# A change to a kernel

A Trainium2 kernel in raw Bass. Each change is traced through the code before it is run; then its result is given, and at the end why.

## The inputs

From the reference program:

~~~python
D_MODEL = 1024
BATCH = 1
SEQ = 128
DEPTH = 1
DEC_BATCH = 1
DEC_SEQ = 512
PAST_LEN = 256
GRID_W = 64
N_HEADS = 8
KV_HEADS = 2
Q_PER_KV = N_HEADS // KV_HEADS
HEAD_DIM = 64
ATTN_WIDTH = N_HEADS * HEAD_DIM
KV_WIDTH = KV_HEADS * HEAD_DIM
Q_BLOCK = 128
ROPE_THETA = 10000.0
ROPE_PAIRS = HEAD_DIM // 4
R_HEADS = 8
R_HEAD_DIM = 64
R_WIDTH = R_HEADS * R_HEAD_DIM
DECAY_RANK = 64
ICLR_RANK = 64
GATE_RANK = 128
R_IN_WIDTH = 3 * R_WIDTH + DECAY_RANK + ICLR_RANK + GATE_RANK
IN_WIDTH = ATTN_WIDTH + 2 * KV_WIDTH + R_IN_WIDTH + 2 * D_MODEL
D_FF = 2816
N_MOD = 6
NORM_EPS = 1e-6
GN_EPS = 64e-5
DECAY_OFFSET = 0.5
kernel_name = "hybrid_dit_attn_rwkv7_prefix_step"
~~~

The reference program's inputs, by name, type and shape:

~~~text
x_prompt: float32 [1, 128, 1024]
x_sample: float32 [1, 512, 1024]
cache_k: float32 [1, 1, 2, 256, 64]
cache_v: float32 [1, 1, 2, 256, 64]
state_rwkv: float32 [1, 1, 2, 8, 64, 64]
c: float32 [1, 1024]
c_ctx: float32 [1024]
w_ada: float32 [1, 1024, 6144]
b_ada: float32 [1, 6144]
norm1_g: float32 [1, 1024]
w_in: float32 [1, 1024, 4608]
q_norm_g: float32 [1, 64]
k_norm_g: float32 [1, 64]
rwkv_conv: float32 [1, 3, 1792]
rwkv_w0: float32 [1, 2, 512]
rwkv_w2: float32 [1, 2, 64, 512]
rwkv_a0: float32 [1, 2, 512]
rwkv_a2: float32 [1, 2, 64, 512]
rwkv_g2: float32 [1, 128, 512]
rwkv_k_k: float32 [1, 512]
rwkv_k_a: float32 [1, 512]
rwkv_r_k: float32 [1, 8, 64]
rwkv_ln_g: float32 [1, 512]
rwkv_ln_b: float32 [1, 512]
w_attn_br: float32 [1, 512, 1024]
w_rwkv_br: float32 [1, 512, 1024]
w_out: float32 [1, 1024, 1024]
norm2_g: float32 [1, 1024]
ffn_up: float32 [1, 1024, 5632]
ffn_conv: float32 [1, 3, 5632]
ffn_down: float32 [1, 2816, 1024]
final_norm_g: float32 [1024]
~~~

## The kernel

This version passes the check below. Parts that the changes do not touch are left out, as marked.

~~~python
from contextlib import ExitStack
import numpy as np
import concourse.bass as bass
from concourse import mybir
ALU = mybir.AluOpType
ACT = mybir.ActivationFunctionType
F32 = mybir.dt.float32
F32R = mybir.dt.float32r
I32 = mybir.dt.int32
AX = mybir.AxisListType.X
ds = bass.ds
P = 128
# ... lines 13 to 15 left out
LAT, CTX = 512, 128
# ... lines 17 to 29 left out
LEVELS = (2, 4, 8, 16)
CH = 64
QK = 2 * 2 * 768 + 2 * 4 * LAT
QA = QK + 2 * P + 7 * 2 * 192
NC = T // CH
NG = 5
# ... lines 36 to 40 left out
    at, n = {}, 0
# ... lines 42 to 44 left out
        at[name] = n
        n += w
    return at, n
def const_columns():
    at, n = {}, 0
    for name, w in (("ident", P), ("sel", 2), ("blk", P), ("rot", P), ("i64", CH), ("mar", 4 * CH), ("near", 2 * CH),
                    ("lev", len(LEVELS) * 2 * CH), ("last", 2 * CH), ("reset", T), ("cos", LAT), ("sin", LAT),
                    ("heads", 8)):
        at[name] = n
        n += w
    return at, n
def constants():
    at, n = const_columns()
# ... lines 58 to 73 left out
    put("i64", np.concatenate([np.eye(CH)] * 2))
    r, c = i[:, None] % CH, np.arange(CH)[None, :]
    put("mar", np.stack([np.stack([r < c, r <= c], 1), np.stack([r > c, r >= c], 1)], 1) * 1.0)
    put("near", np.stack([(r // 2 == c // 2) & (r < c), (r // 2 == c // 2) & (r > c)], 1) * 1.0)
    def half(a, m):
        return a % (2 * m) >= m
    lev = []
    for m in LEVELS:
        same = r // (2 * m) == c // (2 * m)
        lev.append(np.stack([same & half(r, m) & ~half(c, m), same & ~half(r, m) & half(c, m)], 1))
    put("lev", np.stack(lev, 1) * 1.0)
    put("last", np.stack([~half(r, 32) & half(c, 32), half(r, 32) & ~half(c, 32)], 1) * 1.0)
    put("reset", np.broadcast_to((np.arange(T) % CH != 0) * 1.0, (P, T)))
    f32 = np.float32
    row = np.repeat(np.arange(LAT // 64), 64).astype(f32)
# ... lines 89 to 94 left out
class Steps:
# ... lines 96 to 103 left out
    def last(self, ins):
        self.need(self.do(ins))
    def enter(self, i, per):
        self.before, self.per = self.n + 0, per
# ... lines 108 to 112 left out
def build(nc, io):
# ... lines 114 to 128 left out
    def sb(name, shape, dt=F32):
        n = 4 * int(np.prod(shape[1:]))
        t = nc.alloc_sbuf_tensor_at(name, shape, dt, offset=spot[0])
        spot[0] += (n + 31) // 32 * 32
        assert spot[0] <= top, (name, spot[0])
        return t
    def sem(name):
        return ctx.enter_context(nc.semaphore(name))
    ps = ctx.enter_context(nc.psum_tensor("ps", [P, 8, 512], F32))
    psf = ps[:, :, :].rearrange("p b n -> p (b n)")
    def bank(b, n=512, off=0):
        return psf[:, b * 512 + off:b * 512 + off + n]
# ... lines 141 to 158 left out
    whi, wlo = zip(*[[sb(f"{name}{s}", [P, WEL], F32R) for name in ("whi", "wlo")] for s in range(2)])
# ... lines 160 to 188 left out
    def attention_inputs(at, name):
# ... lines 190 to 192 left out
        k, q0, q1, kc, v = (qa[:, a:b] for a, b in zip(edges, edges[1:]))
# ... lines 194 to 211 left out
    pt = [sb(f"pt{s}", [P, 6, LAT]) for s in range(2)]
    cdiag = [pt[s][:, 4, :].rearrange("p (t n) -> p t n", t=4) for s in range(2)]
    rden = pt[1][:, 3, :]
    nmax = sb("nmax", [P, 40])
    den, lnd, nlse = (sb(name, [P, 32]) for name in ("den", "log_den", "neg_lse"))
    lse_hi = sb("lse_hi", [P, 32], F32R)
    lse_cols = sb("lse_columns", [P, 4, 64])
    early_tb = spot[0]
    spot[0] = raw_at
    q2f = [sb(f"q_and_lse{s}", [P, 4, LAT]) for s in range(2)]
    assert spot[0] == ring_at
    q2 = [q[:, :, :].bitcast(F32R) for q in q2f]
    aout = raw[0][:, :].rearrange("p (j n) -> p j n", j=4)
    assert early_tb + 24 * T <= qa_used_at
    spot[0] = h_end
    ar0 = sb("ar0", [P, 2, NC, 2, CH])
    ksum = [sb(f"ksum{s}", [P, T]) for s in range(2)]
    late_tb = spot[0]
    assert late_tb <= qa_at
    spot[0] = qa_at
    uc = [sb(f"uc{s}", [P, 3, T]) for s in range(2)]
    kt = [sb(f"kt{s}", [P, 2, T]) for s in range(2)]
    last_tb = spot[0]
    spot[0] += 4 * T
    bt = [sb(f"bt{s}", [P, 2, T]) for s in range(2)]
    ecs = [sb(f"ecs{s}", [P, 2, 3 * NC]) for s in range(2)]
    ex = [sb(f"ex{s}", [P, 2 * 3 * NC]) for s in range(2)]
    kfc = [sb(f"kfc{s}", [P, 2]) for s in range(2)]
    ar = [ar0, sb("ar1", [P, 2, NC, 2, CH])]
    hpw = [sb(f"hpw{s}", [P, 4 * P]) for s in range(2)]
# ... lines 242 to 247 stand in the diff
        out = []
        for j in range(9):
            if it:
                spot[0] = early_tb + 4 * T * j if j < 6 else last_tb if j == 8 else late_tb + (4 * ESIZE + 31) // 32 * 32 * (j - 6)
            elif j == 0:
                spot[0] = after_ring
            out.append(sb(f"tb{it}_{j}", [P, ESIZE if j in (6, 7) else T]))
            assert it or spot[0] <= norm_end
        return out
    tbs = [temporaries(it) for it in range(2)]
    spot[0] = ring_at
    akm, abm, bkt, rm = ([[], []] for _ in range(4))
    for g in (1, 0):
        for name, made in (("akm", akm), ("abm", abm), ("bkt", bkt)):
            for s in range(2):
                made[s].insert(0, sb(f"{name}{s}_{g}", [P, 2, 2, 2, CH]))
        if g:
            tm = [sb(f"tm{s}", [P, 2, 2, CH]) for s in range(2)]
# ... lines 266 to 277 stand in the diff
    spot[0] = ring_half
    ep = [[ysum[s][:, :, :].rearrange("p t n -> p (t n)")] + [sb(f"ep{s}_{j}", [P, T]) for j in range(1, 4)] for s in range(2)]
    spot[0] = qa_used_at
    bhi, blo = (sb(name, [P, 6, TP], F32R) for name in ("branch_hi", "branch_lo"))
    blo67 = [sb(f"branch_lo{k}", [P, TP], F32R) for k in (6, 7)]
    staged = [b[:, :].bitcast(F32) for b in blo67]
    gld_at = 8 * 18132
    assert spot[0] <= gld_at
    spot[0] = after_ring
    bhi67 = [sb(f"branch_hi{k}", [P, TP], F32R) for k in (6, 7)]
    bhi, blo = ([b[:, k, :] for k in range(6)] + [x[:, :] for x in more] for b, more in ((bhi, bhi67), (blo, blo67)))
    assert spot[0] <= after_ring + 2 * 2592
    spot[0] = gld_at
    gld = [sb(f"gld{s}", [P, 2, TP]) for s in range(2)]
    m1 = [sb(f"m1_{s}", [P, TP]) for s in range(2)]
    m2 = [sb(f"m2_{s}", [P, TP]) for s in range(2)]
    mhi = [sb(f"mhi{k}", [P, TP], F32R) for k in range(KD)]
    mlo = [sb(f"mlo{k}", [P, TP], F32R) for k in range(KD)]
    adl = [sb("adl0", [P, KD, 512])]
    adrow = [sb(f"adrow{s}", [P, 512]) for s in range(2)]
    assert spot[0] <= top, spot[0]
    spot[0] = norm_end
    x1 = sb("x1", [P, KD, TP])
    x1_end = spot[0]
    adl.append(sb("adl1", [P, KD, 512]))
    assert spot[0] <= gld_at
    spot[0] = x1_end
    h2hi = [sb(f"h2hi{k}", [P, TP], F32R) for k in range(KD)]
    h2lo = [sb(f"h2lo{k}", [P, TP], F32R) for k in range(KD)]
    af_at = spot[0]
# ... lines 308 to 329 left out
    i64 = cc("i64", CH)
    mar = cc("mar", 4 * CH).rearrange("p (d n) -> p d n", d=2)
    near = cc("near", 2 * CH).bitcast(I32).rearrange("p (d n) -> p d n", d=2)
    lev = cc("lev", len(LEVELS) * 2 * CH).bitcast(I32).rearrange("p (l d n) -> p l d n", l=len(LEVELS), d=2)
    last = cc("last", 2 * CH).bitcast(I32).rearrange("p (d n) -> p d n", d=2)
# ... lines 335 to 340 left out
        at = b * 512 + FLAT
# ... lines 342 to 346 left out
    def steps_of(ap, n=2):
        return ap.rearrange("p (d q n) -> p d q n", d=2, q=n)
# ... lines 349 to 377 left out
    rw_ld = [[sem(f"rwkv_loaded{it}_{s}") for s in range(2)] for it in range(2)]
# ... lines 379 to 381 left out
    pe_g = [sem(f"chunk_products{s}") for s in range(2)]
    dv_g = [sem(f"chunk_vector{s}") for s in range(2)]
    ac_g = [sem(f"chunk_scalar{s}") for s in range(2)]
    po_g = [sem(f"chunk_levels{s}") for s in range(2)]
# ... lines 386 to 409 left out
    LAGGED = ("P0", "U0", "S0", "Y0", "P1", "U1", "S1", "Y1")
    PE_ST = ["KB", "KA", "P0", "H1", "U0", "G1", "S0", "Y0", "H2", "G2", "P1", "H3", "U1", "G3", "S1", "Y1", "H4", "G4",
             "TR", "H5", "G5"]
    DV_ST = ["AB", "R0", "T0", "AK", "C1", "V1", "S0", "C2", "V2", "C3", "V3", "S1", "Y1", "C4", "V4", "V5"]
    AC_ST = ["P0", "H1", "U0", "H2", "P1", "H3", "U1", "Y1", "H4", "TR", "H5"]
    PO_ST = ["R0"]
    ADDED = (0, 3, 4)
    def in_order(names):
        for r in range(NG + 1):
            for name in names:
                g = r - (name in LAGGED)
                none = name == "S1" and g == NG - 1 or name == "Y1" and (
                    names is DV_ST and g not in ADDED or names is AC_ST and g in ADDED[1:])
                if 0 <= g < NG and not none:
# ... lines 424 to 427 left out
    for names in (PE_ST, DV_ST, AC_ST, PO_ST):
        COUNT[id(names)] = {stage: n + 1 for n, stage in enumerate(in_order(names))}
    def at_stage(names, it, g, name):
        count = COUNT[id(names)]
        return it * len(count) + count[g, name]
    def tile_of(g, d):
        return NT - 1 if g == 0 else g - 1 if d == 0 else NG - 1 - g
    def chunk_of(g, d, q):
        return 2 * tile_of(g, d) + (q if d == 0 else 1 - q)
# ... lines 437 to 439 left out
        at = 1024 * ((n + 1) % 3)
# ... lines 441 to 443 left out
    def columns_of(s, first, second, n=1):
        return ex[s][:, first:second + 1:second - first].unsqueeze(2).broadcast_to([P, 2, CH])
    @block.sync
    def _(sp):
# ... lines 448 to 470 left out
        for it in range(2):
            for s in range(2):
                sp.wait_ge(dv_g[s], at_stage(DV_ST, it, 0, "S1"))
# ... lines 474 to 526 left out
    def _(gp):
        phase_over(gp, 1)
        for kv in range(2):
            gp.dma_start(k2[:, kv, 512:768], ck_d[kv]).then_inc(cache_ld, 16)
        gp.dma_start(vo[:, 4:6, :, 64:128], cv_d.rearrange("p t (g n) -> p t g n", g=2)).then_inc(cache_ld, 16)
        for a in (0, 128):
            gp.memset(vo[:, :, :, a:a + 64].rearrange("p t g n -> p (t g) n"), 1.0).then_inc(ones_set, 1)
        for i in range(6):
            for s in range(2):
                gp.wait_ge(conv_done, 2 * i + s + 1)
                gp.dma_start(u_s[2 * i + s], uout[s][:, :]).then_inc(u_st[s], 16)
        gp.wait_ge(qst_done, 5)
        gp.dma_start(qa_s[:, 0:QK], qa_made[:, 0:QK]).then_inc(qa_st[0], 16)
        gp.dma_start(nk_d, qkv[:, 4, C0:C0 + CTX]).then_inc(kv_st, 16)
        gp.dma_start(nv_d, qkv[:, 5, C0:C0 + CTX]).then_inc(kv_st, 16)
        gp.dma_start(qc_s, qkv[:, 0:4, C0:C0 + CTX]).then_inc(qa_st[1], 16)
        gp.wait_ge(vt_copied, 1)
        gp.wait_ge(cache_ld, 48)
        gp.wait_ge(ones_set, 2)
        gp.dma_start(qa_s[:, QK:QA], qa_made[:, QK:QA]).then_inc(qa_st[1], 16)
        gp.wait_ge(kv_st, 32)
        gp.wait_ge(qa_st[0], 16)
        for s in range(2):
            gp.wait_ge(u_st[s], 16 * 6)
        gp.wait_ge(qa_st[1], 32)
        u_of = u_s.rearrange("(j h) p n -> h p j n", j=3)
        for s in range(2):
            gp.dma_start(hpw[s][:, :], hpw_d[s]).then_inc(rw_ld[0][s], 16)
            gp.dma_start(uc[s][:, :, :], u_of[s]).then_inc(rw_ld[0][s], 16)
        def presets(it, groups=range(NG)):
            for g, name, s in paired(PO_ST):
                if g not in groups:
                    continue
# ... lines 560 to 566 stand in the diff
                    gp.wait_ge(tile_done, 2 * BLK_BR)
                    presets(0, (0,))
                gp.wait_ge(tile_evac, 2 * i + s + 2 * (NBLK_U + NBLK_Q) + 3)
                gp.dma_start(gate_s[i, :, s, :], gout[s][:, :]).then_inc(g_st[s], 16)
        presets(0, range(1, NG))
        for s in range(2):
            gp.wait_ge(po_g[s], len(COUNT[id(PO_ST)]))
        for p in range(2):
            gp.memset(q2f[p][64:128], 0.0).then_inc(q2_zero, 1)
        gp.wait_ge(q2_zero, 2)
        for s in range(2):
            gp.wait_ge(g_st[s], 16 * NBLK_G)
        phase_over(gp, 2)
        phase_over(gp, 3)
        for s in range(2):
            gp.wait_ge(rw_st[s], 16)
            gp.dma_start(staged[s], br_s[s]).then_inc(b_ld[s], 16)
        for x in (bhi, blo):
            for k in range(4):
                for a, n in ((0, 1), (L0 + LAT, 1), (C0 + CTX, 2)):
                    gp.memset(x[k][:, a:a + n].bitcast(F32), 0.0).then_inc(pads_set, 1)
        gp.wait_ge(pads_set, 24)
        presets(1)
        gp.wait_ge(b_lo, 4)
        gp.wait_ge(pe_g[0], at_stage(PE_ST, 1, NG - 1, "Y1"))
        for f in range(KD):
            if f >= 2:
                gp.wait_ge(mf_done, f - 1)
            gp.dma_start(gld[f % 2][:, :, :], gate_s[f]).then_inc(gl_ld[f % 2], 16)
        gp.wait_ge(tile_done, 2 * BLK_OUT)
        gp.wait_ge(mf_done, KD)
# ... lines 598 to 600 left out
    def _(pe):
        def dense_tile(s, j, ks, xh, xl, outs, width, stop=True):
            for n, k in enumerate(ks):
                hi = whi[s][:, k * width + j * P:k * width + j * P + P]
                lo = wlo[s][:, k * width + j * P:k * width + j * P + P]
                first, last = n == 0, n == len(ks) - 1
                for w, x in ((hi, xl[n]), (lo, xh[n]), (hi, xh[n])):
                    for o, v in zip(outs, halves(x)):
                        mm = pe.matmul(o, w, v, start=first, stop=last and w is hi and x is xh[n])
                    first = False
# ... lines 611 to 620 left out
        def dense_first(b, rows, xh, xl):
            pe.wait_ge(lo_done, b + 1)
            pe.wait_ge(hi_done, b + 1)
            for k in range(KD):
                pe.wait_ge(h_done, rows + k + 1)
                for j in range(2):
                    hi = whi[b % 2][:, k * 256 + j * P:k * 256 + j * P + P]
                    lo = wlo[b % 2][:, k * 256 + j * P:k * 256 + j * P + P]
                    for q, (w, x) in enumerate(((hi, xl[k]), (lo, xh[k]), (hi, xh[k]))):
                        for o, v in zip(out_halves(2 * j), halves(x)):
# ... lines 631 to 642 left out
        def square_sum(x, outs, first, last):
            for o, v in zip(outs, halves(x)):
                mm = pe.matmul(o, onesr[:, :].bitcast(F32), v, start=first, stop=last)
# ... lines 646 to 682 left out
        def turn_v():
            pe.wait_ge(arot_used, 5)
            for t in range(NT):
                src = qkv[:, 5, (L0 + t * P if t < 4 else C0):(L0 + t * P if t < 4 else C0) + P]
                mm = pe.transpose(bank(7 - t // 4, P, P * (t % 4)), src, ident)
# ... lines 688 to 695 left out
        def chunk_stage(it, g, name, s):
            b0, b1, b2, b3 = range(4 * s, 4 * s + 4)
            half = [slice(64 * h, 64 * h + 64) for h in range(2)]
            q = int(name[1]) if name in LAGGED else None
            def dv(n, gg=g):
                pe.wait_ge(dv_g[s], at_stage(DV_ST, it, gg, n))
            def ac(n, gg=g):
                pe.wait_ge(ac_g[s], at_stage(AC_ST, it, gg, n))
            def tokens(d, q):
                c = chunk_of(g, d, q)
                return slice(CH * c, CH * c + CH)
            def state(n):
                return smid[s] if g == 0 else si[s][(2 * g - 2 + n) % 2]
            first = g == 0 and q == 0
            if name in ("KB", "KA"):
                if g == 0:
                    pe.wait_ge(dv_prep, 10 * it + 10)
                elif name == "KA":
                    dv("V5", g - 1)
                else:
                    ac("H5", g - 1)
                b, src = (b1, bt[s]) if name == "KB" else (b0, kt[s])
                for d in range(2):
                    for q in range(2):
                        for r in half:
                            mm = pe.matmul(bank(b, P, P * (2 * d + q))[r], src[r, d, tokens(d, q)],
                                           ar[s][r, d, chunk_of(g, d, q), :, :].rearrange("p a n -> p (a n)"),
                                           start=True, stop=True)
            elif name == "TR":
                if g > 0:
                    dv("S1", g - 1)
                else:
                    ac_turned(it, s)
                for d in range(2):
                    for q in range(2):
                        for n, src in enumerate((bt[s], kt[s])):
                            for r in half:
                                mm = pe.matmul(bank(b2, CH, CH * (4 * d + 2 * q + n))[r], src[r, d, tokens(d, q)], ident[r, r],
# ... lines 734 to 780 stand in the diff
                    out = bank(b2, CH, 2 * P + CH * d)
                    if not first:
                        for r in half:
                            pe.matmul(out[r], ident[r, r], state(q)[r, d, :], start=True, stop=False)
                    for r in half:
                        pe.matmul(out[r], bkt[s][g % 2][r, d, q, 1, :], vt64[s][r, chunk_of(g, d, q), :], start=first, stop=False)
                    for r in half:
# ... lines 788 to 798 stand in the diff
                    for r in half:
                        pe.matmul(out[r], vt64[s][r, c, :], akm[s][g % 2][r, d, q, 1, :], start=True, stop=False)
                    for r in half:
                        mm = pe.matmul(out[r], uw[s][r, d, :], abm[s][g % 2][r, d, q, 1, :], start=False, stop=first)
                    if not first:
                        for r in half:
                            mm = pe.matmul(out[r], state(q)[r, d, :], ar[s][r, d, c, 1, :], start=False, stop=True)
            mm.then_inc(pe_g[s], 1)
        def ac_turned(it, s):
            pe.wait_ge(vt_turned[s], it + 1)
        def turn_values(it, s):
            for c in range(NC):
                for h in range(2):
                    r = slice(64 * h, 64 * h + 64)
                    mm = pe.matmul(bank(4 * s + 2 if it else 4 + 2 * s, CH, CH * c)[r], uc[s][r, 2, CH * c:CH * c + CH], ident[r, r], start=True,
                                   stop=True)
            mm.then_inc(pe_vt[s], 1)
        def chunks(it):
            for s in range(2):
                if it:
                    turn_values(it, s)
                else:
                    pe.wait_ge(vt_turned[s], 1)
            for g, name, s in paired(PE_ST):
                if it == 0 and g == 0 and s == 0 and name in ("KB", "TR"):
                    pe.wait_ge(tile_evac, 2 * BLK_BR + (1 if name == "KB" else 2))
                chunk_stage(it, g, name, s)
            for j in range(4):
                for s in range(2):
                    if j == 0:
                        pe.wait_ge(dv_g[s], at_stage(DV_ST, it, NG - 1, "Y1"))
# ... lines 830 to 849 left out
        def prepare_product(it, n):
# ... lines 851 to 855 left out
            else:
# ... lines 857 to 860 left out
                rows = slice(64 * low, 64 * low + 64)
# ... lines 862 to 889 left out
        def row_scores(n):
# ... lines 891 to 894 left out
            for keys in (slice(0, 512), slice(512, 768)):
# ... lines 896 to 899 left out
        def lse_turn(half, b):
            pe.wait_ge(lse_done, half + 1)
# ... lines 902 to 904 left out
        def context_rows():
            for j in range(4):
                for p in range(2):
                    rows = slice(64 * p, 64 * p + 64)
# ... lines 909 to 923 left out
        def context_scores():
            for p in range(2):
                pe.wait_ge(diag_done, 1 + p)
                pe.matmul(bank(6 + p), onesr[:, :].bitcast(F32), cdiag[p].rearrange("p t n -> p (t n)"), start=True, stop=False)
                rows = slice(64 * p, 64 * p + 64)
# ... lines 929 to 1006 left out
        def out_first():
# ... lines 1008 to 1010 left out
            for k in range(KD):
# ... lines 1012 to 1016 left out
                for q, (w, x) in enumerate(((hi, mlo[k]), (lo, mhi[k]), (hi, mhi[k]))):
                    for o, v in zip(out_halves(0), halves(x)):
# ... lines 1019 to 1049 left out
        def down_unit(n, s, k, again=False):
# ... lines 1051 to 1054 left out
            for f in (2, 3, 0, 1) if k == 0 and not again else range(4):
# ... lines 1056 to 1062 left out
                for q, (w, x) in enumerate(((hi, xl), (lo, xh), (hi, xh))):
                    for o, v in zip(outs, halves(x, TP - 2)):
# ... lines 1065 to 1082 left out
    def _(ac):
# ... lines 1084 to 1090 left out
        def x_rsqrt():
            ac.wait_ge(sq_used, KD)
            st.last(ac.activation(rs[:, :], tile(4), ACT.Ln, scale=1.0 / D, bias=EPS))
# ... lines 1094 to 1104 left out
        def modulate(n, scale, shift_at, hi):
            for k in range(KD):
# ... lines 1107 to 1114 left out
                ac.activation(hi[k][:, :], hf[k % 2][:, :], ACT.Copy).then_inc(hh_done, 1)
        def split_hi(b, s):
            ac.activation(whi[s][:, :], raw[s][:, :], ACT.Copy).then_inc(hi_done, 1)
# ... lines 1118 to 1124 left out
        def mod_row(n):
            ac.wait_ge(ada_done, n + 1)
            ac.activation(modrow[:, n * 512:n * 512 + 512], bank(2 + n % 2), ACT.Copy).then_inc(row_done, 1)
# ... lines 1128 to 1141 left out
        def conv_evac(n, j, wcol, fr, fa, conv_k):
# ... lines 1143 to 1145 left out
            ac.activation(fr[j][:, :], tile(2 * j), ACT.Copy)
# ... lines 1147 to 1151 left out
        def q_rsqrt(i):
# ... lines 1153 to 1155 left out
            st.last(ac.activation(arn[i % 2][:, :], psf[:, 2048:2048 + TP], ACT.Ln, scale=1.0 / 64, bias=EPS))
            ac.activation(arn[i % 2][:, :], arn[i % 2][:, :], ACT.Exp, scale=-0.5).then_inc(arn_done, 1)
        def v_turned():
            ac.wait_ge(vt_done, 1)
            for t in range(NT):
                dst = vo[:, t if t < 4 else 6, :, 64:128]
                ins = ac.activation(dst, bank(7 - t // 4, P, P * (t % 4)).rearrange("p (g n) -> p g n", g=2), ACT.Copy)
            ins.then_inc(vt_copied, 1)
        for k in range(6):
# ... lines 1165 to 1168 left out
            ac.activation(qkv[:, k, :], tile(2 * (k % 2)), ACT.Copy).then_inc(tile_evac, 1)
# ... lines 1170 to 1200 left out
        def prep_tanh(it, e, j):
# ... lines 1202 to 1206 left out
            dst, bias = ((tbs[it][3], hw0), (tbs[it][4], ha0))[j]
            ac.activation(dst[:, :], product_of(it, 2 + 2 * e + j), ACT.Tanh, scale=0.5,
# ... lines 1209 to 1223 left out
        def values_turned(it):
            for s in range(2):
                ac.wait_ge(pe_vt[s], it + 1)
                at = 4 * s + 2 if it else 4 + 2 * s
                ac.activation(vt64[s][:, :, :].rearrange("p t n -> p (t n)"), bank(at, T), ACT.Copy).then_inc(vt_turned[s], 1)
# ... lines 1229 to 1250 left out
                        prep_tanh(0, t // 2 - 2, n)
                    key_factor(0, t // 2 - 2)
                elif 4 <= t < 12:
                    prep_decays(0, t // 2 - 2)
                elif t == 14:
                    ac.wait_ge(dv_prep, 10)
                    values_turned(0)
        def attention_hi(k):
            ac.activation(bhi[k][:, L0:L0 + LAT], aout[:, k, :], ACT.Copy)
            ac.activation(bhi[k][:, C0:C0 + CTX], qc[:, k, :], ACT.Copy).then_inc(b_hi, 1)
        def rwkv_hi(k, of):
            ac.activation(bhi[k], of, ACT.Copy).then_inc(b_hi, 1)
        def between_stages(g, name):
            if name in ("H2", "H4") and 1 <= g <= 3:
                k = 2 * g - 2 + (name == "H4")
                if k < 4:
                    attention_hi(k)
                else:
                    ac.wait_ge(b_ld[k - 4], 16)
                    rwkv_hi(k, staged[k - 4])
            if g == NG - 1 and name in ("U0", "U1"):
                q = int(name[1])
                if q == 0:
                    ac.wait_ge(w_ld[0], 8 * BLK_BR + 16)
                cols = slice(4 * P * 2 * q, 4 * P * 2 * q + 4 * P * 2)
                ac.activation(whi[0][:, cols], raw[0][:, cols], ACT.Copy).then_inc((half_hi, hi_done)[q], 1)
        def chunks(it):
            if it:
                values_turned(1)
            for g, name, s in paired(AC_ST):
# ... lines 1281 to 1290 stand in the diff
                    ins = ac.activation(ysum[s][:, NT - 1, :], bank(b3, P, P * place_of(g, 0)), ACT.Copy)
                else:
                    t0, t1 = sorted((tile_of(g, 0), tile_of(g, 1)))
                    ins = ac.activation(ysum[s][:, t0:t1 + 1:t1 - t0, :], bank(b3, 2 * P).rearrange("p (d n) -> p d n", d=2), ACT.Copy)
                ins.then_inc(ac_g[s], 1)
                if it and s:
                    between_stages(g, name)
            for s in range(2):
                ac.wait_ge(dv_e[s], 3 * it + 1)
                ac.activation(ep[s][2][:, :], ep[s][1][:, :], ACT.Square).then_inc(ac_e[s], 1)
            ac.activation(scrap[:, :], onesr[:, 0:1].bitcast(F32), ACT.Ln)
            for s in range(2):
                at = (4 * s + 2) * 512
                ac.wait_ge(pe_e[s], 4 * it + 2)
                ac.activation(ep[s][2][:, :], psf[:, at:at + T], ACT.Ln, scale=1.0 / 64, bias=GN_EPS).then_inc(ln_done, 1)
            for s in range(2):
                ac.wait_ge(ln_done, 2 * it + s + 1)
                ac.activation(ep[s][2][:, :], ep[s][2][:, :], ACT.Exp, scale=-0.5).then_inc(ac_e[s], 1)
            for s in range(2):
                ac.wait_ge(rwo_done, 2 * it + s + 1)
                if it:
                    rwkv_hi(6 + s, rwo[s][:, :])
        chunks(0)
        phase_over(ac, 2)
        def between_heads(i):
            if i == 1:
                key_squares(1)
            elif 2 <= i < 4:
                key_norm_log(1, i - 2)
            elif i == 4:
# ... lines 1321 to 1334 left out
        def denominator_logs(half):
            ac.wait_ge(rexp_done, 16 * half + 16)
            ac.activation(lnd[:, 16 * half:16 * half + 16], den[:, 16 * half:16 * half + 16], ACT.Ln).then_inc(lnd_done, 1)
# ... lines 1338 to 1371 left out
        def ada_row(n):
            ac.wait_ge(ada_done, n + 1)
            ac.wait_ge(modt_done, n - 2)
            ac.activation(adrow[n % 2][:, :], bank(4), ACT.Copy).then_inc(row_done, 1)
        ac.wait_ge(w_ld[1], 8 * BLK_BR + 16)
        split_hi(BLK_BR + 1, 1)
        for f in range(KD):
# ... lines 1379 to 1383 left out
            ac.activation(mhi[f][:, :], m1[f % 2][:, :], ACT.Copy).then_inc(m_hi, 1)
# ... lines 1385 to 1394 left out
        st.last(ac.activation(rs[:, :], tile(6), ACT.Ln, scale=1.0 / D, bias=EPS))
# ... lines 1396 to 1398 left out
        def up_block(b, j0, s, first, split):
            for j in range(2):
                conv_evac(2 * b + j, j, pc("fconv", 6 * j0 + 3 * j + 1), fraw, facc, None if first else 2 * j0 + NU + j - 1)
# ... lines 1402 to 1410 left out
        def down_hi(n, s, k, first):
            ac.wait_ge(wd_ld[s], 8 * (n - s) + 16)
            if not first:
                ac.wait_ge(d_used, n - 1)
            second = first and s == 1
            ac.activation(whi[0][:, 512:1024] if second else whi[s][:, 0:512], raw[s][:, 0:512], ACT.Copy)
            ac.activation((dhi_second if second else dhi[s])[:, :], af[:, k, :], ACT.Copy).then_inc(d_hi, 1)
# ... lines 1418 to 1437 left out
        st.last(ac.activation(yrs[:, :], tile(0), ACT.Ln, scale=1.0 / D, bias=EPS))
        ac.activation(yrs[:, :], yrs[:, :], ACT.Exp, scale=-0.5).then_inc(rs_done, 1)
    @block.vector
    def _(dv):
# ... lines 1442 to 1449 left out
        def scaled(n, k, src):
            TT(xr[n][k % len(xr[n])][:, :], src[:, k, :], rs[:, :], ALU.mult).then_inc(xr_done, 1)
        def modulate(n, src, hi, lo, made):
            ahead = len(xr[n])
            for k in range(made, ahead):
                scaled(n, k, src)
            for k in range(KD):
                dv.wait_ge(hh_done, n * KD + k + 1)
                TT(lo[k][:, :], hf[k % 2][:, :], hi[k][:, :].bitcast(F32), ALU.subtract).then_inc(h_done, 1)
                if k + ahead < KD:
                    scaled(n, k + ahead, src)
# ... lines 1461 to 1471 left out
        st.last(STT(sc, sc, 1.0, cin, ALU.add, ALU.mult))
# ... lines 1473 to 1484 left out
        def mod_columns(at, n, b, off=0):
            return TT(modT[:, at:at + n, :], bank(b, 2 * n, off).rearrange("p (k c) -> p k c", c=2),
                      pc("bada", at, n).unsqueeze(2).broadcast_to([P, n, 2]), ALU.add)
        def one_plus(dst, at, g):
            return STT(dst[:, :, :], modT[:, at:at + KD, :], 1.0, pc(g, 0, KD).unsqueeze(2).broadcast_to([P, KD, 2]),
                       ALU.add, ALU.mult)
        dv.wait_ge(modt_done, ADA_EARLY - 1)
        st.last(mod_columns(0, 16, 6))
# ... lines 1493 to 1497 left out
        def convolve(n, j, taps, fr, fa, outs):
            dv.wait_ge(tile_evac, n + 3)
            st.last(STT(fa[j][:, 1:TP - 1], fr[j][:, 0:TP - 2], taps(0), fa[j][:, 1:TP - 1], ALU.mult, ALU.add))
# ... lines 1501 to 1503 left out
        def u_tile(n, t, dst, wait_stored):
# ... lines 1505 to 1507 left out
            convolve(n, j, lambda q: pc("rconv", 3 * t + q), craw, cacc,
                     ((L0, LAT, dst[:, 0:LAT]), (C0, CTX, dst[:, LAT:T])))
# ... lines 1510 to 1520 left out
        def roped(i):
# ... lines 1522 to 1526 left out
            if j < 4:
                TT(row, rt1[:, :], rt2[:, :], ALU.add).then_inc(aq_done, 1)
                dv.wait_ge(aq_done, i)
                for h in range(2):
                    half = qkv[64 * h:64 * h + 64, j, L0:L0 + LAT]
                    ins = dv.tensor_copy(qst[h][0:64, j, :], half)
                st.last(ins)
                for h in range(2):
                    half = qkv[64 * h:64 * h + 64, j, L0:L0 + LAT]
                    ins = TT(qst[h][64:128, j, :], half, qst[h][0:64, j, :].bitcast(F32), ALU.subtract)
                ins.then_inc(qst_done, 1)
            else:
                for kv in range(2):
                    rows = slice(64 * kv, 64 * kv + 64)
                    ins = TT(k2[:, kv, 0:LAT], rt1[rows, :], rt2[rows, :], ALU.add)
                dv.wait_ge(cache_ld, 48)
                st.last(ins)
                for h in range(2):
                    ins = dv.tensor_copy(kst[64 * h:64 * h + 64, 0], k2[:, :, :])
                st.last(ins)
# ... lines 1547 to 1562 left out
        def prepare(it):
# ... lines 1564 to 1566 left out
            for s in range(2):
# ... lines 1568 to 1575 left out
                for d in range(2):
                    dv.wait_ge(prep_read, 10 * it + 4 * s + 5 + 2 * d)
                    st.last(TS(lw[:, :], lw[:, :], -EHALF, -EHALF, ALU.mult, ALU.add))
                    st.last(dv.tensor_tensor_scan(ci[:, :], reset, lw[:, :], 0.0, ALU.mult, ALU.add))
                    yield
                    mid, end = by_chunk(ci[:, :])[:, :, CH // 2 - 1], by_chunk(ci[:, :])[:, :, CH - 1]
                    e = ecs[s][:, d, :]
                    dv.tensor_copy(e[:, 0:NC], mid)
                    TS(cim[:, :, 0], mid, -1.0, None, ALU.mult)
                    st.last(TT(e[:, NC:2 * NC], end, mid, ALU.subtract))
                    TT(e[:, 2 * NC:3 * NC - 1], e[:, NC:2 * NC - 1], e[:, 1:NC], ALU.add)
                    TT(cim[:, :, 1:CH + 1], by_chunk(ci[:, :]), mid.unsqueeze(2).broadcast_to([P, NC, CH]), ALU.subtract)\
                        .then_inc(dv_prep, 1)
                    kd = ksum[s] if d == 0 else tb[0]
                    dv.wait_ge(kf_done, 4 * it + 2 * s + d + 1)
                    m_kd = st.do(TT(kd[:, :], tb[0][:, :], uk, ALU.mult))
                    yield
                    if d == 0:
                        dv.wait_ge(dv_prep, 10 * it + 5 * s + 1)
                    dv.wait_ge(prep_read, 10 * it + 4 * s + 6 + 2 * d)
                    STT(tb[1][:, :], rate[:, :], 1.0, kk[:, :], ALU.add, ALU.mult).then_inc(b_made, 1)
                    st.need(m_kd)
                    if d == 1:
                        TT(ksum[s][:, :], ksum[s][:, :], kd[:, :], ALU.add)
                    yield
                    dv.wait_ge(ac_prep, 8 * it + 2 * s + 5 + d)
                    before, at = slice(0, CH), slice(1, CH + 1)
                    ea, er, eb = (up[:, :, before], up[:, :, at], cim[:, :, at]) if d == 0 else \
                        (cim[:, :, at], cim[:, :, before], up[:, :, before])
                    STT(ar[s][:, d, :, 0, :], by_chunk(kk[:, :]), -1.0, ea, ALU.mult, ALU.mult)
                    TT(ar[s][:, d, :, 1, :], by_chunk(uc[s][:, 0, :]), er, ALU.mult)
                    yield
                    dv.wait_ge(b_made, 4 * it + 2 * s + d + 1)
                    TT(by_chunk(kt[s][:, d, :]), by_chunk(kd[:, :]), eb, ALU.mult)
                    STT(by_chunk(bt[s][:, d, :]), by_chunk(tb[1][:, :]), 0.5, eb, ALU.mult, ALU.mult).then_inc(dv_prep, 1)
                    yield
        def chunk_stage(it, g, name, s):
# ... lines 1613 to 1618 stand in the diff
                dv.wait_ge(pe_g[s], at_stage(PE_ST, it, g, n))
            if name in ("AB", "AK"):
                b, dst = (b1, abm[s]) if name == "AB" else (b0, akm[s])
                product("KB" if name == "AB" else "KA")
                ins = TT(dst[g % 2][:, :, :, :, :].rearrange("p d q a n -> p d q (a n)"), steps_of(bank(b)),
# ... lines 1624 to 1641 stand in the diff
                n = 2 * g - 2 + q
                if g == 0:
                    dst, f = (smid[s], (28, 58)) if q == 0 else (stf[s], (19, 38))
                else:
                    dst, f = si[s][(n + 1) % 2], (20 + n, 56 - n)
                if g == 0 and q == 0 and it == 1:
                    dv.wait_ge(ns_st[s], 16)
                ins = TT(dst[:, :, :], bank(b2, P, 2 * P).rearrange("p (d n) -> p d n", d=2), columns_of(s, *f), ALU.mult)
            else:
                product("Y1")
                if g == 0:
                    dv.wait_ge(ac_g[s], at_stage(AC_ST, it, 0, "Y1"))
                    t = ysum[s][:, NT - 1, :]
                    ins = TT(t, bank(b3, P, P * place_of(g, 1)), t, ALU.add)
                else:
                    t0, t1 = sorted((tile_of(g, 0), tile_of(g, 1)))
                    t = ysum[s][:, t0:t1 + 1:t1 - t0, :]
                    ins = TT(t, bank(b3, 2 * P).rearrange("p (d n) -> p d n", d=2), t, ALU.add)
            ins.then_inc(dv_g[s], 1)
        def first_states(it):
            for s in range(2):
                dv.wait_ge(ex_done[s], 2 * it + 2)
                ins = TT(si[s][0][:, :, :], stv[s], columns_of(s, 0, 47), ALU.mult)
            ins.then_inc(sl_done, 1)
        def lows(k):
            dv.wait_ge(b_hi, k + 1)
            if k < 4:
                for at, of in ((slice(L0, L0 + LAT), aout[:, k, :]), (slice(C0, C0 + CTX), qc[:, k, :])):
                    ins = TT(blo[k][:, at], of, bhi[k][:, at].bitcast(F32), ALU.subtract)
            else:
                ins = TT(blo[k], staged[k - 4] if k < 6 else rwo[k - 6][:, :], bhi[k].bitcast(F32), ALU.subtract)
            ins.then_inc(b_lo, 1)
        def first_weights_lo(q):
# ... lines 1675 to 1678 left out
            cols = slice(4 * P * 2 * q, 4 * P * 2 * q + 4 * P * 2)
# ... lines 1680 to 1682 left out
        def between_stages(g, name):
            if name in ("V2", "V4") and 1 <= g <= 3:
                lows(2 * g - 2 + (name == "V4"))
            if g == NG - 1 and name == "S0":
                first_weights_lo(0)
        def epilogue(it):
# ... lines 1689 to 1702 left out
            for s in range(2):
# ... lines 1704 to 1706 left out
                st.last(STT(y, y, pc("lng", 2 * it + s), ep[s][2][:, :], ALU.mult, ALU.mult))
                dv.wait_ge(dv_e[s], 3 * it + 3)
                st.last(STT(y, e3, pc("lnb", 2 * it + s), y, ALU.add, ALU.add))
# ... lines 1710 to 1723 left out
        first = prepare(0)
        for t in range(2 * NBLK_G):
# ... lines 1726 to 1731 left out
            if 4 <= t < 12:
                for part in range((3 if t % 4 == 2 else 4) if t % 2 == 0 else 2):
                    next(first)
# ... lines 1735 to 1741 left out
        def lse_columns(half):
            at = slice(16 * half, 16 * half + 16)
            dv.wait_ge(lnd_done, half + 1)
            dv.wait_ge(max_done, 16 * half + 16)
            st.last(TT(nlse[:, at], nmax[:, at], lnd[:, at], ALU.subtract))
            st.last(dv.tensor_copy(lse_hi[:, at], nlse[:, at]))
            if half:
                dv.wait_ge(lse_turned, 1)
            by_tile = [x.rearrange("p (h t) -> p t h", t=4) for x in (lse_hi[:, at].bitcast(F32), nlse[:, at])]
            dv.tensor_copy(lse_cols[:, :, 4 * half:4 * half + 4], by_tile[0])
            TT(lse_cols[:, :, 8 + 4 * half:12 + 4 * half], by_tile[1], by_tile[0], ALU.subtract).then_inc(lse_done, 1)
# ... lines 1753 to 1770 left out
        def context_diagonals():
# ... lines 1772 to 1775 left out
            st.last(ins)
            for p in range(2):
                TT(cdiag[p], ident.unsqueeze(1).broadcast_to([P, 4, P]),
                   nmax[:, 32 + 4 * p:36 + 4 * p].unsqueeze(2).broadcast_to([P, 4, P]), ALU.mult).then_inc(diag_done, 1)
# ... lines 1780 to 1832 left out
        st.last(mod_columns(16, 8, 6))
        st.last(TS(g1h[:, :, :], modT[:, 16:16 + KD, :], 0.5, None, ALU.mult))
        for o in range(KD):
# ... lines 1836 to 1845 left out
            if o == 6:
                dv.wait_ge(modt_done, 9)
                st.last(mod_columns(24, 16, 5, 16))
# ... lines 1849 to 1854 left out
        st.last(mod_columns(40, 8, 5, 48))
        TS(g2h[:, :, :], modT[:, 40:40 + KD, :], 0.5, None, ALU.mult)
        next_lo(BLK_UP + 1, 1)
        def up_block(b, j0, s, split):
            for j, dst in ((0, fcu), (1, fcg)):
                convolve(2 * b + j, j, lambda q, j=j: pc("fconv", 6 * j0 + 3 * j + q), fraw, facc, ((1, TP - 2, dst[:, :]),))
# ... lines 1861 to 1863 left out
            st.last(STT(fcg[:, :], ftg[:, :], 1.0, fcg[:, :], ALU.add, ALU.mult))
# ... lines 1865 to 1915 left out
def lay_out(i):
# ... lines 1917 to 1937 left out
    state = i["state_rwkv"][0, l].reshape(2, 4, 2, 64, 64).transpose(1, 2, 4, 0, 3).reshape(4, P, P)
    return {
# ... lines 1940 to 1943 left out
        "hpw": np.ascontiguousarray(np.concatenate([wlow, g2w, state], 2)),
# ... lines 1945 to 1950 left out
def kernel(**inputs):
# ... lines 1952 to 1957 left out
    y, nk, nv, ns = (r.results[0][f"out_{k}"] for k, _ in OUTS)
    y = y.transpose(2, 0, 1).reshape(TP, D)
    heads = lambda a: a.reshape(2, 64, CTX).transpose(0, 2, 1)[None, None]
    state = ns.reshape(4, 2, 64, 2, 64).transpose(3, 0, 1, 4, 2).reshape(1, 1, 2, 8, 64, 64)
    return (np.ascontiguousarray(y[None, C0:C0 + CTX]), np.ascontiguousarray(y[None, L0:L0 + LAT]),
            np.ascontiguousarray(heads(nk)), np.ascontiguousarray(heads(nv)), np.ascontiguousarray(state))
~~~

## The check

Each version is built for the chip and then run in the instruction-level simulator with its race detector on. The run must end, and the outputs must be finite and agree with the reference within bounds. A version can fail by a data race, a semaphore race, a deadlock, NaN or inf, wrong values, a read of memory that it has not written, or a refusal by the build. The simulator fills memory that was never written with NaN and refuses most reads of bytes that still belong to an earlier tile.

## Change 1, to the kernel above

~~~diff
--- before.py
+++ after.py
@@ -242,6 +242,7 @@
     wcur = [w[:, 0:2 * P].rearrange("p (d n) -> p d n", d=2) for w in hpw]
     gcur = [w[:, 2 * P:3 * P] for w in hpw]
     stv = [w[:, 3 * P:4 * P].rearrange("p (d n) -> p d n", d=2) for w in hpw]
+    smid = [sb(f"smid{s}", [P, 2, CH]) for s in range(2)]
     assert spot[0] <= keep_u, (spot[0], keep_u)
     ESIZE = NC * (CH + 1)
     def temporaries(it):
@@ -266,12 +267,11 @@
             hm = [sb(f"hm{s}", [P, 2, 2, CH]) for s in range(2)]
             assert spot[0] == ring_half
     for s in range(2):
-        rm[s] += [sb(f"rm{s}_{g}", [P, 2, 2, CH]) for g in range(2)]
+        rm[s] += [sb(f"rm{s}_{g}", [P, 3, 2, CH]) for g in range(2)]
     vt64 = [sb(f"vt64_{s}", [P, NC, CH]) for s in range(2)]
     pw = [sb(f"pw{s}", [P, 2, CH]) for s in range(2)]
     uw = [sb(f"uw{s}", [P, 2, CH]) for s in range(2)]
     si = [[sb(f"si{s}_{n}", [P, 2, CH]) for n in range(2)] for s in range(2)]
-    smid = [sb(f"smid{s}", [P, 2, CH]) for s in range(2)]
     ysum = [sb(f"ysum{s}", [P, NT, P]) for s in range(2)]
     rwo = [sb(f"rwo{s}", [P, TP]) for s in range(2)]
     assert spot[0] <= qa_used_at, (spot[0], qa_used_at)
@@ -560,7 +560,7 @@
                 if g >= 2:
                     gp.wait_ge(pe_g[s], at_stage(PE_ST, it, g - 2, "U1"))
                 gp.tensor_copy(rm[s][g % 2][:, :, :, :].rearrange("p d q n -> p (d q) n"),
-                               i64.unsqueeze(1).broadcast_to([P, 4, CH])).then_inc(po_g[s], 1)
+                               i64.unsqueeze(1).broadcast_to([P, 6, CH])).then_inc(po_g[s], 1)
         for i in range(NBLK_G):
             for s in range(2):
                 if i == NBLK_G - 1 and s == 1:
@@ -734,47 +734,58 @@
                                                start=True, stop=True)
             elif name[0] == "H":
                 l = int(name[1])
-                dv("T0" if l == 1 else f"C{l - 1}")
-                for d in range(2):
-                    for q in range(2):
-                        for r in half:
-                            mm = pe.matmul(bank(b1, CH, CH * (2 * d + q))[r], abm[s][g % 2][r, d, q, 0, :], tm[s][r, d, q, :],
-                                           start=True, stop=True)
+                dv("AK" if l == 1 else f"C{l - 1}")
+                for q in range(2):
+                    for d in range(2):
+                        for r, away in zip(half, half[::-1]):
+                            mm = pe.matmul(bank(b0 + d, CH, CH * q)[away if d else r], abm[s][g % 2][r, d, q, 0, :],
+                                           tm[s][r, d, q, :], start=True, stop=True)
             elif name[0] == "G":
                 l = int(name[1])
                 ac(f"H{l}")
-                dv("AK" if l == 1 else f"V{l - 1}")
-                for d in range(2):
-                    for q in range(2):
-                        for r in half:
-                            left, right = rm[s][g % 2][r, d, q, :], hm[s][r, d, q, :]
+                if l > 1:
+                    dv(f"V{l - 1}")
+                for q in range(2):
+                    for d in range(2):
+                        for r, away in zip(half, half[::-1]):
+                            at = away if d else r
+                            turned, right = rm[s][g % 2][at, 2 * d, q, :], hm[s][at, d, q, :]
                             if l == 5:
-                                left, right = right, left
-                            mm = pe.matmul(bank(b0, CH, CH * (2 * d + q))[r], left, right, start=True, stop=True)
+                                mm = pe.matmul(bank(b0, CH, 4 * CH + CH * (2 * d + q))[at], right, turned, start=True, stop=True)
+                            else:
+                                mm = pe.matmul(bank(b0 + d, CH, 2 * CH + CH * q)[r], turned, right, start=True, stop=True)
             elif name[0] == "P":
                 if q == 0:
                     ac("TR")
+                    if g > 0:
+                        if g - 1 in ADDED:
+                            dv("Y1", g - 1)
+                        else:
+                            ac("Y1", g - 1)
                     if g == 1:
                         pe.wait_ge(sl_done, it + 1)
                     elif g > 1:
                         dv("S1", g - 1)
                 else:
                     dv("S0")
-                for d in range(2):
-                    for r in half:
-                        mm = pe.matmul(bank(b2, CH, CH * d)[r], akm[s][g % 2][r, d, q, 0, :], vt64[s][r, chunk_of(g, d, q), :],
-                                       start=True, stop=first)
-                    if not first:
-                        for r in half:
-                            mm = pe.matmul(bank(b2, CH, CH * d)[r], ar[s][r, d, chunk_of(g, d, q), 0, :], state(q)[r, d, :],
-                                           start=False, stop=True)
+                    if g == NG - 1:
+                        pe.wait_ge(pe_g[s], at_stage(PE_ST, it, g, "Y0"))
+                for n in range(1 if first else 2):
+                    for d in range(2):
+                        for r, away in zip(half, half[::-1]):
+                            left, right = (ar[s][r, d, chunk_of(g, d, q), 0, :], state(q)[r, d, :]) if n else \
+                                (akm[s][g % 2][r, d, q, 0, :], vt64[s][r, chunk_of(g, d, q), :])
+                            mm = pe.matmul(bank(b2 + d, CH, 6 * CH)[away if d else r], left, right, start=n == 0,
+                                           stop=first or n == 1)
             elif name[0] == "U":
                 ac(f"P{q}")
                 if q == 0:
                     dv("V5")
                 for d in range(2):
-                    for r in half:
-                        mm = pe.matmul(bank(b2, CH, P + CH * d)[r], rm[s][g % 2][r, d, q, :], pw[s][r, d, :], start=True, stop=True)
+                    for r, away in zip(half, half[::-1]):
+                        at = away if d else r
+                        mm = pe.matmul(bank(b2 + d, CH, 7 * CH)[r], rm[s][g % 2][at, 2 * d, q, :], pw[s][at, d, :], start=True,
+                                       stop=True)
             elif name[0] == "S":
                 ac(f"U{q}")
                 for d in range(2):
@@ -788,11 +799,6 @@
                         mm = pe.matmul(out[r], bkt[s][g % 2][r, d, q, 0, :], uw[s][r, d, :], start=False, stop=True)
             else:
                 ac(f"U{q}")
-                if q == 0 and g > 0:
-                    if g - 1 in ADDED:
-                        dv("Y1", g - 1)
-                    else:
-                        ac("Y1", g - 1)
                 for d in range(2):
                     c = chunk_of(g, d, q)
                     out = bank(b3, CH, P * place_of(g, d) + CH * (c % 2))
@@ -1281,10 +1287,10 @@
                 b0, b1, b2, b3 = range(4 * s, 4 * s + 4)
                 ac.wait_ge(pe_g[s], at_stage(PE_ST, it, g, name))
                 if name[0] == "H":
-                    ins = ac.activation(hm[s][:, :, :, :].rearrange("p d q n -> p (d q n)"), bank(b1, 4 * CH), ACT.Copy)
+                    ins = ac.activation(hm[s][:, :, :, :].rearrange("p d q n -> p d (q n)"), ps[:, b0:b0 + 2, 0:2 * CH], ACT.Copy)
                 elif name[0] in "PU":
-                    dst, at = (pw[s], 0) if name[0] == "P" else (uw[s], P)
-                    ins = ac.activation(dst[:, :, :].rearrange("p d n -> p (d n)"), bank(b2, P, at), ACT.Copy)
+                    dst, at = (pw[s], 6 * CH) if name[0] == "P" else (uw[s], 7 * CH)
+                    ins = ac.activation(dst[:, :, :], ps[:, b2:b2 + 2, at:at + CH], ACT.Copy)
                 elif name == "TR":
                     ins = ac.activation(bkt[s][g % 2][:, :, :, :, :].rearrange("p d q b n -> p (d q b n)"), bank(b2), ACT.Copy)
                 elif g == 0:
@@ -1613,6 +1619,7 @@
             b0, b1, b2, b3 = range(4 * s, 4 * s + 4)
             each = [P, 2, 2, CH]
             r1, t1 = rm[s][g % 2], tm[s]
+            half = [slice(64 * h, 64 * h + 64) for h in range(2)]
             def mine(n):
                 dv.wait_ge(dv_g[s], at_stage(DV_ST, it, g, n))
             def product(n):
@@ -1624,18 +1631,27 @@
                          mar.unsqueeze(2).broadcast_to([P, 2, 2, P]), ALU.mult)
             elif name == "R0":
                 dv.wait_ge(po_g[s], at_stage(PO_ST, it, g, "R0"))
-                ins = dv.copy_predicated(r1[:, :, :, :], near.unsqueeze(2).broadcast_to(each), steps_of(bank(b1))[:, :, :, 0:CH])
+                made = steps_of(bank(b1))[:, :, :, 0:CH]
+                ins = dv.copy_predicated(r1[:, 0:2, :, :], near.unsqueeze(2).broadcast_to(each), made)
+                for r, away in zip(half, half[::-1]):
+                    ins = dv.copy_predicated(r1[away, 2, :, :], near[r, 1].unsqueeze(1).broadcast_to([CH, 2, CH]), made[r, 1])
             elif name == "V5":
                 product("G5")
-                ins = dv.copy_predicated(r1[:, :, :, :], last.unsqueeze(2).broadcast_to(each), steps_of(bank(b0, 4 * CH)))
+                ins = dv.copy_predicated(r1[:, 0:3:2, :, :], last.unsqueeze(2).broadcast_to(each), steps_of(bank(b0, 4 * CH, 4 * CH)))
             elif name[0] == "C":
                 l = int(name[1])
                 product(f"G{l}")
-                ins = dv.copy_predicated(t1[:, :, :, :], lev[:, l - 1].unsqueeze(2).broadcast_to(each), steps_of(bank(b0, 4 * CH)))
+                ins = dv.copy_predicated(t1[:, :, :, :], lev[:, l - 1].unsqueeze(2).broadcast_to(each),
+                                         ps[:, b0:b0 + 2, 2 * CH:4 * CH].rearrange("p d (q n) -> p d q n", q=2))
             elif name == "T0" or name[0] == "V":
                 mine("R0" if name == "T0" else "C" + name[1])
-                src, dst = (r1, t1) if name == "T0" else (t1, r1)
-                ins = dv.transpose(dst[:, :, :, :].rearrange("p d q n -> p (d q n)"), src[:, :, :, :].rearrange("p d q n -> p (d q n)"))
+                if name == "T0":
+                    ins = dv.transpose(t1[:, :, :, :].rearrange("p d q n -> p (d q n)"),
+                                       r1[:, 0:2, :, :].rearrange("p d q n -> p (d q n)"))
+                else:
+                    for r, away in zip(half, half[::-1]):
+                        dv.transpose(r1[away, 2, :, :].rearrange("p q n -> p (q n)"), t1[r, 1, :, :].rearrange("p q n -> p (q n)"))
+                    ins = dv.transpose(r1[:, 0, :, :].rearrange("p q n -> p (q n)"), t1[:, 0, :, :].rearrange("p q n -> p (q n)"))
             elif name[0] == "S":
                 q = int(name[1])
                 product(name)
~~~

### Trace

1. Hunks in order.
- `smid` (2 × 512 B) moves from the ring region to after `stv`.
- `rm` grows to `[P, 3, 2, CH]`; the Pool preset broadcasts 6 copies of `i64`.
- PE H: l=1 waits `dv("AK")` instead of T0; the output goes to `bank(b0 + d, CH, CH * q)`, halves swapped for d=1.
- PE G: the AK wait is dropped; it reads `rm[at, 2*d]`; it writes b0+d at column 128+64q, and G5 writes b0 at 256 onwards.
- PE P: takes over the Y1(g-1) waits, gains a self-wait on Y0, and writes b2+d at column 384.
- PE U: writes b2+d at column 448.
- PE Y: the Y1(g-1) waits are removed.
- ACT H/P/U: two-bank reads.
- DVE R0, V5, C, T0, V: new slot 2, copies and transposes across halves.

2. Space. `rm` grows by 4 × 512 = 2048 B and `smid` frees 1024 B, net +1024 B against `qa_used_at`; +1024 B against `keep_u`. Neither limit is printed, so no total can be formed. Who else uses `smid`'s new bytes is in lines left out.

3. Order of stages. Round r runs lagged names at g = r-1, the others at g = r.
PE, round 0: KB KA H1 G1 H2 G2 H3 G3 H4 G4 TR H5 G5 (g=0). Round 1: KB(1) KA(1) P0(0) H1(1) U0(0) G1(1) S0(0) Y0(0) H2(1) G2(1) P1(0) H3(1) U1(0) G3(1) S1(0) Y1(0) H4(1) G4(1) TR(1) H5(1) G5(1). Round 5: P0 U0 S0 Y0 P1 U1 Y1 (g=4).
`paired` is left out. The Trainium skill, "PSUM — Partial Sum Buffer", states that matmuls start and complete in program order, so a PE wait covers all later matmuls. It also warns that two row tiles may not write one bank × quadrant together.

4. Banks b0 and b1, DVE readers. Does H1, now writing b0 as well, overwrite KA or KB before they are read? DV_ST is AB, R0, T0, AK; a count at AK implies T0 (for `tm`) and the reads of b1 and b0. `dv("AK" if l == 1 ...)` closes it, and also covers G1.
G_l writes columns 128–255 after `ac(f"H{l}")`, so ACT has left both banks. C_l reads after `product(f"G{l}")`; ACT's H_{l+1} follows PE H_{l+1}, which waits C_l. G5 follows `ac("H5")`; KA(g+1) waits V5(g). KB(g+1) writes b1 after `ac("H5", g - 1)`; C4's read of b1 precedes PE H5 and so ACT H5. V5 reads b0 alone, so KB may run beside it.

5. Row tiles in b0/b1. H: d=0 has rows r to partitions r of b0; d=1 has rows r to partitions `away` of b1. Within H each bank × quadrant has one row tile. G, l<5, d=1: rows `at = away`, output `[r]` of b1, the same pairing as H. KB writes b1 with rows r to r, the other pairing. KB→H1 is separated by the AK wait (AB waits KB). G4(g)→KB(g+1): G4 is complete via C4, PE H5, ACT H5. G5 writes b0 at `[at]` from rows `at`, the pairing b0 always has.

6. Banks b2 and b3. P now writes b3 columns 384–447 and U 448–511. Y writes at `P * place_of(g, d) + CH * (c % 2)`; readers take `bank(b3, 2 * P)` or places 0/1, so columns 0–255 by those reads, disjoint. S sits at b2 columns 256–383, disjoint from 384–511.
Does P0(g) collide with the Y1(g-1) readers? g-1=0: `dv("Y1", 0)`, and DVE Y1(0) waits ACT Y1(0). g-1=1,2: `ac("Y1")`, which exists for them. g-1=3: DVE. Y0(g) follows P0(g) on PE, so the removed waits are inherited. ACT P0(g) reads b3 after PE P0(g), hence after DVE Y1(g-1).
ACT P0 reads b2, b3: the next PE write is U0, after `ac("P0")`. ACT U0 reads both: S0 and Y0 each wait `ac("U0")`. P1 waits `dv("S0")`, the reader of b2. DVE S0 precedes P1 and ACT P1. DVE S1(g) reads b2 while Y1 writes b3 only; TR(g+1) waits `dv("S1", g - 1)`. P0(g) waits `ac("TR")`. DVE Y1(g) follows PE Y1(g), which waited ACT U1.

7. Row tiles in b3. P (d=1) and U (d=1) use the swapped pairing; Y uses r to r. Y0(g)→P1(g): for g<4, H2(g+1), G2(g+1) lie between, and G2 waits ACT H2(g+1), which waits PE H2(g+1), later than Y0, so Y0 is complete. For g=4 nothing lies between and the new `pe.wait_ge(pe_g[s], ... "Y0")` closes it. U→Y: `ac(f"U{q}")`. Y1(g-1)→P0(g): the waits of step 6. P→U: `ac(f"P{q}")`.

8. Accumulation in P. n=0 sets `start` once per bank × half: (b2, r), (b3, away); n=1 adds on the same outputs. `start` clears bits over the bank: Y0's groups open and close within the stage, and Y1 restarts, so only bits are lost, and Y0's data in b3 stays for the Y1 readers.

9. Values and partitions. Slot 2 at `away` holds direction 1 of head r. R0 writes it from `made[r, 1]` under `near[r, 1]`, over the identity preset (`i64` is the same in both halves). T0 transposes slots 0:2, contiguous, into `tm` unswapped. H d=1 lands at `away`, ACT copies bank d into `hm[:, d]`, so `hm[away, 1]` is head r. G uses `rm[at, 2]`, `hm[at, 1]` and returns to `[r]`, as C expects. V moves `t1[r, 1]` to `r1[away, 2]`. G5 leaves d=1 at `at`; V5 writes slots `0:3:2` at the same partitions, and `last` depends on the row modulo 64. U: `rm[at, 2]`, `pw[at, 1]`, output `[r]`, so `uw` stays unswapped. Every read has a writer.

10. DVE neighbours and operands. R0's three writes go to slot 0:2 and two halves of slot 2, disjoint; all follow the `po_g` wait. The Trainium skill, "DVE: scalar operands, raw-bit mode, write accounting and state across instructions", calls the DVE queue in-order; the increment rides on the last instruction, as with `qst_done`. T0 reads only slots 0:2 after `mine("R0")`. V1 overwrites slot 2 after C1, G1. R0's inputs: mask in SBUF at r, data in PSUM at r, one PSUM input; output to another half has 64 partitions, starts 0/64. The Trainium skill, "VectorE: DVE Perf Modes", refuses only differing SBUF inputs. On a transpose into the other half the Trainium skill does not say; this stays a residual risk. Pool's preset waits U1(g-2), still the last reader of `rm`.

11. Deadlock: P0(g) in round g+1 waits on Y1(g-1) from round g; H1 waits AK, which waits KA, behind AB, R0 and T0 on DVE. No cycle.

12. Weighing. No certain fault was found. Residual risks: the two space asserts, cross-half transpose legality, the unseen `place_of`. The riskiest new access is P1(4) writing b3 with swapped row tiles straight after Y0(4), closed by the added self-wait on "Y0". The forecast is a pass.

Verdict before the run: it passes the check (chance of passing: 72 in 100).

### Result

The version passed the check. It also gave the right result on a Trainium2 chip.

## Why change 1 passed

A near version failed with a data race:

~~~text
PsumBankConflict: PSUM bank conflict (core 0): PE WRITE(ps) and the earlier PE WRITE(ps) both use PSUM bank 3, partitions 64-95, and nothing orders them: the earlier instruction is PE instruction #3590 and engine PE is only synchronized with PE instructions through #3566. PSUM collision: two Tensor Engine matmuls from different row tiles (stationary operands at SBUF partitions 64 and 0, tiling mode 64x64) write the same PSUM bank quadrant (partitions 64-127 and 64-127) without ordering. The PE array runs different row tiles of one tiling mode concurrently; on trn2 this is NRT error 1004 (PSUM_COLLISION) at 4 or more fp32 columns per matmul and silently wrong sums at 1-2 columns.
[cut]
~~~

From that version to this one:

~~~diff
--- before.py
+++ after.py
@@ -769,4 +769,6 @@
                 else:
                     dv("S0")
+                    if g == NG - 1:
+                        pe.wait_ge(pe_g[s], at_stage(PE_ST, it, g, "Y0"))
                 for n in range(1 if first else 2):
                     for d in range(2):
~~~

The weak place is bank b3. P now writes `bank(b2 + d, CH, 6 * CH)[away if d else r]`, so for d=1 rows 64–127 write partitions 0–63 and rows 0–63 write partitions 64–127. Y writes b3 with rows r to partitions r. The PSUM page cited in step 3 states the rule: different row tiles of one tiling mode may not write one bank × quadrant at the same time; program order does not separate them.

P0(g) waits for the readers of Y1(g-1). For P1(g) with g<4, G2(g+1) lies between; its `ac(f"H{l}")` implies that PE H2(g+1), and so Y0(g), has completed. For g=4, P1 directly follows Y0. Its remaining wait `dv("S0")` covers PE only through S0, which precedes Y0. The line `pe.wait_ge(pe_g[s], at_stage(PE_ST, it, g, "Y0"))` closes this gap.

The near version lacks that line. Its message names bank 3 (b3 for s=0), partitions 64–127 and stationary operands at partitions 64 and 0. That fits Y0's rows 64–127 against P1's rows 0–63 written to `away`. It does not name the stages, so #3590 is likely Y0(4), and #3566 likely ends an S0 stage. The message and the skill page agree: error 1004 at 4 or more columns, and these matmuls have 64. No chip run of the near version is shown.

The trace in hindsight. Step 7 decided it: it found the swapped pairing in b3 and the self-wait on "Y0" for g=4. Step 3 rested on the left-out `paired`, step 6 on the left-out `place_of`, step 2 on unprinted limits and on unseen users of `smid`'s new bytes. The pass settles the two space asserts, the Y columns against 384–511, and `smid`'s placement. The correct result on the chip settles the transposes into the other half that step 10 left open.

To carry over. When a change makes matmuls write a PSUM bank from the other row tile, check every neighbouring PE writer of that bank × quadrant for a completion wait, above all in the last trip, where the stages that gave an implied wait are absent.
